# A change to a kernel

A Trainium2 kernel in Tile. Each change is traced through the code before it is run; then its result is given, and at the end why.

## The inputs

From the reference program:

~~~python
D_MODEL = 2048
BATCH = 1
SEQ = 256
DEPTH = 1
GDN_HEADS = 8
GDN_DK = D_MODEL // 16
GDN_DV = D_MODEL // GDN_HEADS
GDN_QK = GDN_HEADS * GDN_DK
GDN_V = GDN_HEADS * GDN_DV
CONV_WIDTH = 4
RET_HEADS = 8
RET_DK = D_MODEL // 16
RET_DV = D_MODEL // RET_HEADS
RET_QK = RET_HEADS * RET_DK
RET_V = RET_HEADS * RET_DV
ROPE_BASE = 10000.0
CHUNK = 64
D_FF = ((8 * D_MODEL // 3 + 255) // 256) * 256
EPS = 1e-6
IN_SPLITS = (2 * GDN_QK + GDN_V, GDN_V, GDN_HEADS, GDN_HEADS,
             RET_QK, RET_QK, RET_V, RET_V, D_MODEL, D_MODEL)
N_IN = sum(IN_SPLITS)
kernel_name = "hybrid_gdn_retention_gated_merge"
_drawn_inputs = setup_inputs
def setup_inputs(seed: int = 0) -> dict:
    key = jax.random.key(seed)
    ks = jax.random.split(key, 16)
    f32 = jnp.float32
    x = jax.random.normal(ks[0], (BATCH, SEQ, D_MODEL), f32)
    norm1_w = 1.0 + 0.02 * jax.random.normal(ks[1], (DEPTH, D_MODEL), f32)
    w_in = jax.random.normal(ks[2], (DEPTH, D_MODEL, N_IN), f32) * D_MODEL ** -0.5
    conv_w = jax.random.normal(ks[3], (DEPTH, CONV_WIDTH, 2 * GDN_QK + GDN_V), f32) * CONV_WIDTH ** -0.5
    a_log = jnp.log(jax.random.uniform(ks[4], (DEPTH, GDN_HEADS), f32, 1.0, 16.0))
    dt = jnp.exp(jax.random.uniform(ks[5], (DEPTH, GDN_HEADS), f32, float(np.log(1e-3)), float(np.log(1e-1))))
    dt_bias = dt + jnp.log(-jnp.expm1(-dt))
    gdn_norm_w = 1.0 + 0.02 * jax.random.normal(ks[6], (DEPTH, GDN_DV), f32)
    ret_norm_w = 1.0 + 0.02 * jax.random.normal(ks[7], (DEPTH, RET_V), f32)
    w_out = jax.random.normal(ks[8], (DEPTH, D_MODEL, D_MODEL), f32) * D_MODEL ** -0.5
    norm2_w = 1.0 + 0.02 * jax.random.normal(ks[9], (DEPTH, D_MODEL), f32)
    w_gate = jax.random.normal(ks[10], (DEPTH, D_MODEL, D_FF), f32) * D_MODEL ** -0.5
    w_up = jax.random.normal(ks[11], (DEPTH, D_MODEL, D_FF), f32) * D_MODEL ** -0.5
    w_down = jax.random.normal(ks[12], (DEPTH, D_FF, D_MODEL), f32) * D_FF ** -0.5
    norm_f_w = 1.0 + 0.02 * jax.random.normal(ks[13], (D_MODEL,), f32)
    return {"x": x, "norm1_w": norm1_w, "w_in": w_in, "conv_w": conv_w, "a_log": a_log,
            "dt_bias": dt_bias, "gdn_norm_w": gdn_norm_w, "ret_norm_w": ret_norm_w,
            "w_out": w_out, "norm2_w": norm2_w, "w_gate": w_gate, "w_up": w_up,
            "w_down": w_down, "norm_f_w": norm_f_w}
def setup_inputs(seed=0):
    import zlib
    import numpy as np
    out = dict(_drawn_inputs(seed))
    spreads = {}
    factors = {'norm1_w': 3.097,
     'gdn_norm_w': 26.863,
     'ret_norm_w': 26.787,
     'norm2_w': 12.971,
     'norm_f_w': 7.703}
    for name, (base, spread) in spreads.items():
        noise = np.random.default_rng([zlib.crc32(name.encode()), seed]).standard_normal(out[name].shape)
        drawn = base * np.exp(spread * noise) if base else spread * noise
        out[name] = __import__('jax').numpy.asarray(drawn.astype(out[name].dtype))
    for name, factor in factors.items():
        out[name] = (out[name] * factor).astype(out[name].dtype)
    return out
~~~

## The kernel

This version passes the check below. Parts that the changes do not touch are left out, as marked.

~~~python
from contextlib import ExitStack
import concourse.bass as bass
import concourse.tile as tile
from concourse import mybir
from concourse._compat import with_exitstack
F32 = mybir.dt.float32
F32R = mybir.dt.float32r
AF = mybir.ActivationFunctionType
ALU = mybir.AluOpType
P = 128
D = 2048
KT = D // P
S = 256
NC = S // P
EPS = 1e-6
# ... lines 16 to 18 left out
NWARM = 10
HOLD, SUMS_AT = 2, 14
EARLY = 28
Q2 = 2
SQ = 4
W_AT0, W_AT, W_TR0, W_TR = 6, 1, 5, 1
PAUSE_M, PAUSE_P = 2, 2
SP_BEFORE, SP_AFTER = 2, 1
SBLK = [(), (2, 3), (2, 3), (3,)]
SPOS = [(), ((7, 7), (16, 8)), ((6, 9), (15, 9)), ((10, 14),)]
SIDE = [(b, i) for b in range(NBLK) for i in SBLK[b]]
# ... lines 30 to 41 stand in the diff
C_MK = C_IC + 32
C_COS = C_MK + 5 * 32
C_SIN = C_COS + S
C_END = C_SIN + S
@with_exitstack
def kernel_body(
    ctx: ExitStack, tc: tile.TileContext,
    xT, wab, wqk, wtm, wsm, wout, wgate, wup, wst, wdown,
    w1, w2, wf, convw, alog, dtb, gnw, rnw, cst, dmat, out,
):
    nc = tc.nc
    V, A_, PE, G = nc.vector, nc.scalar, nc.tensor, nc.gpsimd
    PSUM = bass.MemoryType.PSUM
    con = ctx.enter_context(tc.tile_pool(name="con", bufs=1))
    wts = ctx.enter_context(tc.tile_pool(name="wts", bufs=2))
    act = ctx.enter_context(tc.tile_pool(name="act", bufs=1))
    pp = ctx.enter_context(tc.tile_pool(name="pp", bufs=2, space=PSUM))
    mx = ctx.enter_context(tc.tile_pool(name="mx", bufs=2, space=PSUM))
    sp = ctx.enter_context(tc.tile_pool(name="sp", bufs=4, space=PSUM))
    turns_of = {"unit": 0, "mix": 0}
    sp_free = []
    def ps_sums(name):
        return sp.tile([P, 512], F32, tag="sp", name=name)
# ... lines 65 to 70 left out
    def ps_mix(name):
        if first[0] and unit[0] < EARLY:
            return ps_turn("mix", [("mx", mx), ("pp", pp)], name)
        return ps_turn("mix", [("mx", mx), ("sp", sp)] if sums_away() else [("mx", mx)], name)
    def ps_unit(name):
# ... lines 76 to 80 left out
    def find_free():
        pair = [u[1] == PAIR for u in units]
        sp_free[:] = [not any(pair[max(0, i - SP_AFTER):i + SP_BEFORE]) for i in range(len(units))]
        busy = [i for i, p in enumerate(pair) if p]
        for i in busy:
            if i + 1 < len(units) and any(pair[i + 1:i + 8]):
                for k in range(i, i + 8):
                    sp_free[min(k, len(units) - 1)] = False
    units = []
    loaded = []
    events = {}
    done = [0]
# ... lines 93 to 95 left out
    def wtile(tag, name, dt=F32R):
        bufs = WBUFS[tag]
        if tag in more:
            pool, n = more[tag]
            n[0] += 1
            if n[0] % (bufs + 1) == 0:
                return pool.tile([P, 2048], dt, tag=tag, name=f"{tag}_{name}")
        return wts.tile([P, 2048], dt, tag=tag, name=f"{tag}_{name}", bufs=bufs)
    fetched = []
    def fetch_next(pieces=1):
        i = len(fetched)
        src, n, name, _ = units[i]
        raw = wtile("raw", name, F32)
        fetched.append(raw)
        if n == PAIR:
            fetch_pair(src, raw)
# ... lines 112 to 118 stand in the diff
    split_ins = {}
    def split_part(i, r):
        _, n, name, _ = units[i]
        if len(parts) == i:
            parts.append((wtile("hi", name), wtile("lo", name)))
        hi, lo = parts[i]
        w = fetched[i][:, 256:2048] if n == PAIR else fetched[i]
        ia = A_.activation(hi[:, r], w[:, r], AF.Copy)
        iv = V.tensor_tensor(out=lo[:, r], in0=w[:, r], in1=hi[:, r].bitcast(F32), op=ALU.subtract)
        split_ins[i] = ia.ins, iv.ins
    def load_next(pieces=1):
# ... lines 130 to 132 left out
        if len(parts) == i:
            split_part(i, slice(0, 1792 if units[i][1] == PAIR else units[i][1]))
        loaded.append(parts[i])
    def fetch_pair(src, raw):
        rv = raw.rearrange("p (s n) -> p s n", s=8)
        nc.sync.dma_start(raw[:, 0:1024], src)
        V.tensor_tensor(out=rv[:, 4:6], in0=rv[:, 0:1].to_broadcast([P, 2, 256]), in1=rv[:, 1:3], op=ALU.subtract)
        V.tensor_tensor(out=rv[:, 6], in0=rv[:, 2], in1=rv[:, 4], op=ALU.subtract)
        V.tensor_tensor(out=rv[:, 7], in0=rv[:, 3], in1=rv[:, 6], op=ALU.subtract)
    def after(n, fn):
        events.setdefault(done[0] + n, []).append(fn)
    def chain(gen):
        def step():
            try:
                next(gen)
            except StopIteration:
                return
            after(1, step)
        step()
    def run_units(upto=None):
        while unit[0] < (len(units) if upto is None else upto):
            i = unit[0]
            ahead = i + 1 + (AHEAD if first[0] else AHEAD2)
            while len(fetched) < min(len(units), ahead + FETCH):
                fetch_next()
            while len(loaded) < min(len(units), ahead):
                load_next()
            hi, lo = loaded[i]
            loaded[i] = fetched[i] = parts[i] = None
            unit[0] += 1
            done[0] += 1 if units[i][1] != PAIR or not first[0] else 0
            units[i][3](hi, lo)
            for fn in events.pop(done[0], []):
                fn()
    def flush():
        while events:
            done[0] += 1
            for fn in events.pop(done[0], []):
                fn()
    def feature_major(src, nk, ah, al, name, evac):
        o = []
        def begin():
            o.append(ps_unit(f"ps_{name}")[:, :S])
        def products(hi, lo, k0, k1):
            for k in range(k0, k1):
                PE.matmul(o[0], hi[:, k * P:(k + 1) * P], ah[:, k, :], start=(k == 0), stop=False)
                PE.matmul(o[0], hi[:, k * P:(k + 1) * P], al[:, k, :], start=False, stop=False)
            for k in range(k0, k1):
                PE.matmul(o[0], lo[:, k * P:(k + 1) * P], ah[:, k, :], start=False, stop=(k == nk - 1))
        def compute(hi, lo):
            begin()
            g = nk if unit[0] != 3 or not first[0] else nk // Q2
            for k in range(0, nk, g):
                products(hi, lo, k, k + g)
            evac(o[0])
        compute.steps = begin, products, lambda: evac(o[0])
        units.append((src, nk * P, name, compute))
    def start_pair(before):
        c = [units[i][3].steps for i in range(2)]
        for i in range(2):
            fetched.append(wtile("raw", units[i][2], F32))
            parts.append((wtile("hi", units[i][2]), wtile("lo", units[i][2])))
            loaded.append(parts[i])
        for q in range(4):
            before(q)
            r = slice(512 * q, 512 * q + 512)
            for i in range(2):
                nc.sync.dma_start(fetched[i][:, r], units[i][0][:, r])
                split_part(i, r)
        def both(*_):
            for begin, _, _ in c:
# ... lines 204 to 207 left out
            for _, _, end in c:
                end()
        w = parts[:2]
        units[0] = units[0][:3] + (lambda hi, lo: None,)
        units[1] = units[1][:3] + (both,)
    def token_major(src, uh, ul, name, evac, bank):
        pst = []
        def part(kg):
            def compute(hi, lo):
                if kg == 0:
                    pst.extend(bank(f"ps_{name}_{c}") for c in range(NC))
                for c in range(NC):
                    for j in range(4):
                        k = kg * 4 + j
                        w = hi[:, j * 512:(j + 1) * 512]
                        PE.matmul(pst[c], uh[:, k, c * P:(c + 1) * P], w, start=(k == 0), stop=False)
                        PE.matmul(pst[c], ul[:, k, c * P:(c + 1) * P], w, start=False, stop=False)
                for c in range(NC):
                    for j in range(4):
                        k = kg * 4 + j
                        PE.matmul(pst[c], uh[:, k, c * P:(c + 1) * P], lo[:, j * 512:(j + 1) * 512],
                                  start=False, stop=(k == KT - 1))
                if kg == 3:
                    evac(pst)
# ... lines 232 to 237 stand in the diff
        def lhs(h):
            def a(j, k, c):
                return (ah if h else al)[:, 2 * j + k, c * P:(c + 1) * P]
            def m(j, i):
                return (sh if h else sl)[:, j, i]
            return (
                (lambda j: a(j, 0, 0), 0, 2, 0),
                (lambda j: a(j, 1, 0), 2, 0, 0),
                (lambda j: a(j, 1, 1), 6, 1, 0),
                (lambda j: m(j, 0), 3, 3, 0),
                (lambda j: m(j, 1), 5, 0, 1),
# ... lines 249 to 251 left out
        def part(j):
            def compute(hi, lo):
                if j == 0:
                    T.extend(ps_sums(f"pst_{name}_{i}") for i in range(4))
                for w, h in ((hi, True), (hi, False), (lo, True)):
                    for op, slot, bank, half in lhs(h):
                        PE.matmul(T[bank][:, half * S:(half + 1) * S], op(j), w[:, slot * 256:(slot + 1) * 256],
                                  start=(j == 0 and w is hi and h and half == 0),
                                  stop=(j == KT // 2 - 1 and w is lo), skip_group_check=True)
                if j == KT // 2 - 1:
                    if before:
                        before()
                    finish()
            return compute
        def two(t):
            return t.rearrange("p (a b) -> p a b", a=2)
        def finish():
            Z, s1 = zt(name)
            A_.activation(s1, T[2][:, 0:S], AF.Copy)
            V.tensor_tensor(out=Z[:, 0:2], in0=two(T[0]), in1=s1.unsqueeze(1).to_broadcast([P, 2, S]), op=ALU.add)
            V.tensor_tensor(out=Z[:, 2], in0=T[2][:, S:], in1=Z[:, 1], op=ALU.add)
            V.tensor_tensor(out=Z[:, 3:5], in0=T[3][:, 0:S].unsqueeze(1).to_broadcast([P, 2, S]), in1=Z[:, 1:3],
                            op=ALU.add)
            V.tensor_tensor(out=Z[:, 2:4], in0=two(T[1]), in1=Z[:, 2:4], op=ALU.add)
            then((Z[:, 0:4:3], Z[:, 2:5:2]))
        return [(src[j], PAIR, f"{name}_{j}", part(j)) for j in range(KT // 2)]
    def token_sums(hw, sm, shq, slq):
        A = hw.rearrange("p (a b) t -> p a b t", a=2)
        a11, a21, a12, a22 = A[:, :, 0, 0:P], A[:, :, 0, P:S], A[:, :, 1, 0:P], A[:, :, 1, P:S]
        V.tensor_tensor(out=sm[:, :, 0], in0=a21, in1=a22, op=ALU.add)
        V.tensor_tensor(out=sm[:, :, 2], in0=a21, in1=a11, op=ALU.subtract)
        V.tensor_tensor(out=sm[:, :, 1], in0=sm[:, :, 0], in1=a11, op=ALU.subtract)
        V.tensor_tensor(out=sm[:, :, 3], in0=a12, in1=sm[:, :, 1], op=ALU.subtract)
        def fl4(t):
            return t.rearrange("p a b t -> p (a b t)")
        A_.activation(fl4(shq), fl4(sm), AF.Copy)
        V.tensor_tensor(out=fl4(slq), in0=fl4(sm), in1=fl4(shq).bitcast(F32), op=ALU.subtract)
    def spread(main, other, lead=1, tail=0):
        out, k = [], 0
        span = max(len(main) - lead - tail, 1)
        for i, u in enumerate(main):
            out.append(u)
            upto = min(len(other), max(0, (i + 1 - lead) * len(other) // span)) if i + 1 > lead else 0
            while k < upto:
                out.append(other[k])
                k += 1
        return out + other[k:]
    w1s = con.tile([P, KT], F32, name="w1s")
    cs = con.tile([P, C_END], F32, name="cs")
    ident = cs[:, C_ID:C_ID + P]
    uincl = cs[:, C_U:C_U + P]
    lstr = cs[:, C_L:C_L + P]
    ones = con.tile([P, P], F32, name="ones")
    V.memset(ones, 1.0)
    wz = wts.tile([P, 2048], F32R, tag="lo", name="wz", bufs=WBUFS["lo"])
# ... lines 307 to 311 left out
    mhalf = con.tile([P, 16], F32, name="mhalf")
# ... lines 313 to 315 left out
    def rms_scale(ss, r, name):
        t = con.tile([P, NC], F32, tag="rms_t", name=f"rms_{name}")
        V.tensor_scalar(out=t, in0=ss, scalar1=1.0 / D, scalar2=EPS, op0=ALU.mult, op1=ALU.add)
        G.tensor_tensor(out=r, in0=t, in1=mhalf[:, :NC], op=ALU.pow)
        pb = ps_mix(f"rb_{name}")
        dg = con.tile([P, NC, P], F32, tag="rms_d", name=f"dg_{name}")
        for c in range(NC):
            V.tensor_scalar(out=dg[:, c], in0=ident, scalar1=r[:, c:c + 1], scalar2=None, op0=ALU.mult)
            PE.matmul(pb[:, c * P:(c + 1) * P], ones, dg[:, c], start=True, stop=True)
        return pb
    uh = act.tile([P, KT, S], F32R, tag="a0", name="uh")
    ul = act.tile([P, KT, S], F32R, tag="a1", name="ul")
    xs = act.tile([P, KT, S], F32, tag="a2", name="xs")
    xq = act.tile([P, KT, S], F32, tag="a3", name="xq")
# ... lines 330 to 332 left out
    def t1(name, n=S):
        return mixp.tile([P, 260], F32, tag="t1", name=name, bufs=T1B)[:, :n]
    def t2(name):
        return mixp.tile([P, 512], F32, tag="t2", name=name, bufs=T2B)
    def mt(shape, tag, name, dt=F32):
        return mixp.tile(shape, dt, tag=tag, name=name)
# ... lines 339 to 350 left out
    def z_tiles(name):
        return mt([P, 5, S], "Z", f"Z_{name}"), t1(f"s1_{name}")
    def flat(t):
        return t.rearrange("p a b -> p (a b)")
    def v4(ps, n=P):
        return ps[:, :4 * n].rearrange("p (a b) -> p a b", a=4)
    def cb4(off, n):
        return cs[:, off:off + n].unsqueeze(1).to_broadcast([P, 4, n])
    def conv_unit(b, i, name, dst, then):
        def evac(o):
            if done[0] <= HOLD + 1:
                after(HOLD + 1 - done[0], lambda: finish(o))
            else:
                finish(o)
        def finish(o):
            cb = t1(f"cb_{name}", S + 3)
            G.memset(cb[:, 0:3], 0.0)
            V.tensor_tensor(out=cb[:, 3:], in0=o, in1=rstd_b, op=ALU.mult)
            cv = t1(f"cv_{name}")
            w = cvw[:, b * 8 + i]
            A_.activation(cv, cb[:, 0:S], AF.Copy, scale=w[:, 0:1])
            for j in range(1, 4):
                V.scalar_tensor_tensor(out=cv, in0=cb[:, j:j + S], scalar=w[:, j:j + 1], in1=cv,
                                       op0=ALU.mult, op1=ALU.add)
            sg = t1(f"sg_{name}")
            A_.activation(sg, cv, AF.Sigmoid)
            d = dst()
            V.tensor_tensor(out=d, in0=cv, in1=sg, op=ALU.mult)
            then(d)
# ... lines 380 to 385 left out
    class Merged:
        def __init__(self, part):
            self.part = part
        def __getitem__(self, r):
            _, k, t = r
            return mm[k // (KT // 2)][:, self.part, k % (KT // 2), t]
# ... lines 392 to 399 left out
    def sums_of_u():
        mm["ush"] = act.tile([P, KT // 2, 4, P], F32R, tag="a3", name="ush")
        for q in range(4):
            sa, sv = split_ins[unit[0]]
            with tc.issue_after(sa), tc.issue_after(sv):
                hw = mt([P, 5, S], "Z", f"hw_{q}")[:, 0:4]
                for j in range(4):
                    A_.activation(hw[:, j], xs[:, 4 * q + j], AF.Copy, scale=w1s[:, 4 * q + j:4 * q + j + 1])
                sm = mt([P, NC, 512], "oa", f"sm_{q}").rearrange("p a (b t) -> p a b t", b=4)
# ... lines 409 to 411 left out
    class LateSums:
        def __getitem__(self, r):
            return mm["ush"][r]
    def block(b):
        hs = slice(2 * b, 2 * b + 2)
        T = {}
        def norms(kind, src):
# ... lines 419 to 423 left out
            for p in range(4):
                A_.activation(t1(f"jn_{kind}{b}{p}", P), ps[:, p * P:(p + 1) * P], AF.Square,
                              accum_out=s0[:, p // 2, p % 2:p % 2 + 1])
            ss = mt([P, NC, 2], f"ss{kind}", f"sse_{kind}{b}")
# ... lines 428 to 443 left out
        def head_then(nxt=None, wait=1):
            def then(d):
                if nxt:
                    after(wait, nxt)
            return then
        def triangle():
# ... lines 450 to 539 left out
            vs, qT, at = T["vs"], T["q"], T["at"]
            oa = T["oa"] = mt([P, NC, 512], "oa", f"oa_{b}")
            def two(name, lhs, rhs):
                ps = ps_mix(f"{name}_{b}")
                for h in range(2):
                    PE.matmul(ps[:, h * S:(h + 1) * S], lhs(h), rhs(h), start=True, stop=True)
                return ps
# ... lines 547 to 574 left out
            for c in range(NC):
                for h in range(2):
                    jk = t1(f"jk_{b}_{c}_{h}")
# ... lines 578 to 580 left out
            V.tensor_scalar(out=rqs, in0=T["rq"], scalar1=DK ** -0.5, scalar2=None, op0=ALU.mult)
# ... lines 582 to 593 left out
        def attn():
# ... lines 595 to 604 left out
            at = T["at"] = mt([P, 4, P], "at", f"at_{b}")
# ... lines 606 to 609 left out
        def v_then(h, d):
            def then(vt):
                T[f"vt{h}{d}"] = vt
                if d == 1:
                    after(2 if b == 0 and h == 0 else 1, lambda: v_tokens(h))
            return then
        def v_tokens(h):
# ... lines 617 to 622 left out
            for d in range(2):
                for c in range(NC):
                    PE.transpose(out=pv[:, c * S + d * P:c * S + (d + 1) * P], in_=T[f"vt{h}{d}"][:, c * P:(c + 1) * P],
                                 identity=ident)
# ... lines 627 to 629 left out
        def rot_evac(i):
            def evac(o):
                if i == 0:
                    T["rot"] = mt([P, 4, S], "rv", f"rot_{b}")
                ra = t1(f"ra_{b}_{i}")
                rb_ = t1(f"rb_{b}_{i}")
                V.tensor_tensor(out=ra, in0=o, in1=cosr, op=ALU.mult)
                V.tensor_tensor(out=rb_[0:64], in0=o[64:128], in1=sinr[64:128], op=ALU.mult)
                V.tensor_tensor(out=rb_[64:128], in0=o[0:64], in1=sinr[0:64], op=ALU.mult)
                V.tensor_tensor(out=T["rot"][:, i], in0=ra, in1=rb_, op=ALU.add)
                if i == 3:
                    after(1, scores)
# ... lines 642 to 685 left out
        left = [4]
        def gate_evac(i, which, silu):
            def evac(pst):
                if which + "_done" not in T:
                    after(1, lambda: evac(pst))
                    return
                left[0] -= 1
                if left[0] == 0 and b == NBLK - 1:
                    with tc.high_priority(offset=100):
                        run(pst)
                else:
                    run(pst)
            def run(pst):
                o = T[which]
                for c in range(NC):
                    sg = halves(t2(f"gs_{b}_{i}_{c}"))
# ... lines 702 to 708 left out
                        mm["last"] = V.tensor_tensor(out=halves(T["oa"][:, c]), in0=halves(T["oa"][:, c]),
                                                     in1=halves(T["ob"][:, c]), op=ALU.add).ins
# ... lines 711 to 718 left out
        def merge(j):
# ... lines 720 to 723 left out
            for i in range(2):
                for c in range(NC):
                    f = (2 * j + i) * P
                    PE.transpose(out=ps[:, i * S + c * P:i * S + (c + 1) * P], in_=oa[:, c, f:f + P],
                                 identity=ident)
            if b // 2 not in mm:
                if j == 0:
                    mm["wait"] = flat(mt([P, 5, S], "Z", "wait"))
                A_.activation(mm["wait"][:, 512 * j:512 * j + 512], ps, AF.Copy)
# ... lines 733 to 747 left out
        sides = []
        evacs = [rv_evac] + [gate_evac(i, *g) for i, g in
                             enumerate((("ob", True), ("ob", False), ("oa", True), ("oa", False)))]
        for i, evac in enumerate(evacs):
# ... lines 752 to 754 left out
            else:
                token_major(wtm[MAIN.index((b, i))], uh, ul, f"t{i}" + n,
                            lambda pst, evac=evac: evac([t.rearrange("p (a b) -> p a b", a=2) for t in pst]),
# ... lines 758 to 760 left out
        else:
            src, m, name, compute = units[start]
            units[start] = src, m, name, lambda hi, lo: (compute(hi, lo), prefetch())
        main = units[start:]
        del units[start:]
        return main, sides
    mains, streams = [], []
    for b in range(NBLK):
        main, sides = block(b)
        for i, side in enumerate(sides):
            streams.append((len(mains) + SPOS[b][i][0], SPOS[b][i][1], side))
        mains += main
    for at, over, side in reversed(streams):
# ... lines 774 to 811 left out
        V.tensor_tensor(out=cosr, in0=cosr, in1=rstd_b, op=ALU.mult)
        V.tensor_tensor(out=sinr, in0=sinr, in1=rstd_b, op=ALU.mult)
    def decay():
        V.tensor_tensor(out=wabs, in0=wabs, in1=w1s.unsqueeze(2).to_broadcast([P, KT, 32]), op=ALU.mult)
        pabT = ps_mix("pabT")
        for k in range(KT):
            r = slice(32 * (k % 4), 32 * (k % 4) + 32)
            PE.matmul(pabT[r, 0:S], wabs[:, k], xs[:, k], start=(k < 4), stop=(k >= KT - 4), skip_group_check=True)
        abT = t1("abT")
        V.tensor_copy(abT, pabT[:, 0:S])
        yield
        pab = ps_mix("pab")
        for c in range(NC):
            PE.matmul(pab[:, c * 16:(c + 1) * 16], abT[:, c * P:(c + 1) * P], cs[:, C_IC:C_IC + 16],
# ... lines 826 to 831 left out
        V.tensor_tensor(out=av, in0=ab[:, :, 8:16], in1=dt8.unsqueeze(1).to_broadcast([P, NC, 8]), op=ALU.add)
        A_.activation(beta, ab[:, :, 0:8], AF.Sigmoid)
# ... lines 834 to 838 left out
        A_.activation(tex, tabs, AF.Exp, scale=-1.0)
        tln = mt([P, NC, 8], "tln", "tln")
        A_.activation(tln, tex, AF.Ln, bias=1.0)
        sp = mt([P, NC, 8], "sp", "sp")
        gt = mt([P, NC, 8], "gt", "gt")
        V.scalar_tensor_tensor(out=sp, in0=av, scalar=0.0, in1=tln, op0=ALU.max, op1=ALU.add)
        V.scalar_tensor_tensor(out=gt, in0=sp, scalar=-1.0, in1=ea.unsqueeze(1).to_broadcast([P, NC, 8]),
                               op0=ALU.mult, op1=ALU.mult)
        gflat = gt.rearrange("p c h -> p (c h)")
        yield
        pe_ = ps_mix("pe")
        PE.matmul(pe_[:, 0:16], uincl, gflat, start=True, stop=True)
        PE.matmul(pe_[:, 16:32], lstr, gflat, start=True, stop=True)
        A_.activation(eg.rearrange("p c h -> p (c h)"), pe_[:, 0:16], AF.Exp)
        A_.activation(el.rearrange("p c h -> p (c h)"), pe_[:, 16:32], AF.Exp)
        V.tensor_scalar(out=neg, in0=eg, scalar1=-1.0, scalar2=None, op0=ALU.mult)
        for b in range(NBLK):
            pd = ps_mix(f"pd_{b}")
            lg = v4(t2(f"lg_{b}"))
            for p in range(4):
                c, h = p // 2, 2 * b + p % 2
                V.tensor_scalar(out=lg[:, p], in0=lstr, scalar1=gt[:, c, h:h + 1], scalar2=None, op0=ALU.mult)
                PE.matmul(pd[:, p * P:(p + 1) * P], lg[:, p], uincl, start=True, stop=True)
            A_.activation(flat(Ei[:, b]), pd, AF.Exp)
            V.tensor_tensor(out=Ei[:, b], in0=Ei[:, b], in1=uincl.unsqueeze(1).to_broadcast([P, 4, P]), op=ALU.mult)
    events.setdefault(SUMS_AT, []).append(lambda: chain(sums_of_u()))
    events.setdefault(HOLD + 1, []).insert(0, lambda: (input_norm(), after(1, lambda: chain(decay()))))
    run_units()
    flush()
    mix.__exit__(None, None, None)
    units.clear()
    loaded.clear()
    fetched.clear()
    parts.clear()
    events.clear()
    done[0] = unit[0] = 0
    first[0] = False
    mh, ml = Merged(0), Merged(1)
# ... lines 877 to 883 stand in the diff
        nc.scalar.dma_start(w2s, w2)
        wfs = ffn.tile([P, KT], F32, name="wfs")
        nc.scalar.dma_start(wfs, wf)
        hh = act.tile([P, KT, S], F32R, tag="a0", name="hh")
# ... lines 888 to 1063 stand in the diff
            load_next()
        run_units(MAN0)
# ... lines 1066 to 1078 stand in the diff
    cst = np.zeros((P, C_END), np.float32)
    cst[:, C_ID:C_ID + P] = np.eye(P)
    cst[:, C_U:C_U + P] = i[:, None] <= i[None, :]
    cst[:, C_L:C_L + P] = i[:, None] > i[None, :]
    r, j = (i % 32)[:, None], np.arange(32)[None, :]
    cst[:, C_IC:C_IC + 32] = r == j
    def level(r, j, s):
        return (r // (2 * s) == j // (2 * s)) & ((r // s) % 2 == 1) & ((j // s) % 2 == 0)
    cst[:, C_MK:C_MK + 32] = level(j, r, 1)
    for lv in range(1, 5):
        cst[:, C_MK + 32 * lv:C_MK + 32 * lv + 32] = level(r, j, 1 << lv)
# ... lines 1090 to 1099 left out
    dm = np.concatenate([dm[:, :P, :], dm[:, P:, P:]], axis=2)
    dm = dm.reshape(NBLK, 2, P, 3 * P).transpose(0, 2, 1, 3)
    return cst, np.ascontiguousarray(dm.astype(np.float32))
def kernel(**inputs):
# ... lines 1104 to 1109 left out
    def cols(w, idx):
        k, n = w.shape[0] // P, w.shape[1] // P
        t = w.reshape(k, P, n, P).transpose(2, 1, 0, 3).reshape(n, P, k * P)
        return t if idx is None else t[idx]
    def pairs(ws):
        t = np.stack(ws, axis=1).reshape(KT // 2, 2, P, len(ws), 2, 256)
        t = np.stack([t[:, i, :, :, j] for i, j in ((0, 1), (0, 0), (1, 1), (1, 0))], axis=3)
        return t.transpose(2, 0, 1, 3, 4).reshape(len(ws), KT // 2, P, 1024)
    def groups(w):
        return pairs([w[:, g * P:g * P + 512] for g in SGRP])
# ... lines 1120 to 1135 left out
    conv = a["conv_w"][0].T.reshape(32, P, 4)[sum(gdn, [])].transpose(1, 0, 2)
    cst, dmat = _constants()
    ops = dict(
        xT=x.T.reshape(KT, P, S).transpose(1, 0, 2), wab=wab, wqk=wqk, wtm=wtm, wsm=wsm,
        wout=cols(a["w_out"][0], None), wgate=cols(a["w_gate"][0], STD), wup=cols(a["w_up"][0], STD),
        wst=np.stack([groups(a["w_gate"][0]), groups(a["w_up"][0])], axis=1),
        wdown=cols(a["w_down"][0], None), w1=vec(a["norm1_w"]), w2=vec(a["norm2_w"]), wf=vec(a["norm_f_w"]),
# ... lines 1143 to 1147 left out
    for name, v in ops.items():
        v = np.ascontiguousarray(v)
        arrays[f"in_{name}_dram"] = v
        args.append(nc.dram_tensor(f"in_{name}_dram", v.shape, mybir.dt.from_np(v.dtype), kind="ExternalInput").ap())
    args.append(nc.dram_tensor("out_0_dram", (P, KT, S), F32, kind="ExternalOutput").ap())
# ... lines 1153 to 1156 left out
    return np.ascontiguousarray(o.transpose(2, 1, 0).reshape(1, S, D)).astype(f32, copy=False)
~~~

## The check

Each version is built for the chip and then run in the instruction-level simulator with its race detector on. The run must end, and the outputs must be finite and agree with the reference within bounds. A version can fail by a data race, a semaphore race, a deadlock, NaN or inf, wrong values, a read of memory that it has not written, or a refusal by the build. The simulator fills memory that was never written with NaN and refuses most reads of bytes that still belong to an earlier tile. Tile gives a tile its slot at its first write; tiles of one tag take their slots in the order in which the code first writes them, while other ready work may be reordered; a deadlock over slots is found when the kernel is built.

## Change 1, to the kernel above

~~~diff
--- before.py
+++ after.py
@@ -30,12 +30,15 @@
 MAIN = [(b, i) for b in range(NBLK) for i in range(5) if i not in SBLK[b]]
 MAN0 = 30
 DLY, STEP = 1, 2
-PARTS = [(0, 11, 0), (11, 22, 1), (22, 33, 1), (33, 44, 2)]
-FPOS = [(14, 20), (36, 19), (57, 18), (79, 22)]
-STD = [f for k0, k1, n in PARTS for f in range(k0 + 4 * n, k1)]
-SGRP = [k0 + 4 * g for k0, _, n in PARTS for g in range(n)]
+PARTS = [(0, 3), (3, 6), (6, 9), (9, 11)]
+PLAIN = [0, 2, 5, 8]
+NGRP = 11
+STD = [4 * g + i for g in PLAIN for i in range(4)]
+SGRP = [4 * g for g in range(NGRP) if g not in PLAIN]
+ROW = [(("group", 0), [1]), (("group", 2), [3]), (("down", 0), [4]), (("group", 5), [6]), (("down", 1), [7]),
+       (("group", 8), [9]), (("down", 2), [10]), (("down", 3), [])]
 WBUFS = dict(raw=3, hi=2, lo=2)
-T1B, T2B, F1B = 6, 2, 4
+T1B, T2B = 6, 2
 AHEAD, AHEAD2, FETCH = 1, 2, 1
 C_ID, C_U, C_L = 0, 128, 256
 C_IC = 384
@@ -112,7 +115,10 @@
             return
         for q in range(pieces):
             r = slice(q * n // pieces, (q + 1) * n // pieces)
-            nc.sync.dma_start(raw[:, r], src[:, r])
+            if len(src.shape) == 3:
+                nc.sync.dma_start(raw[:, :n].rearrange("p (f n) -> p f n", f=4), src)
+            else:
+                nc.sync.dma_start(raw[:, r], src[:, r])
             if pieces > 1:
                 split_part(i, r)
     parts = []
@@ -232,6 +238,35 @@
             return compute
         for kg in range(4):
             units.append((src[kg], 2048, f"{name}_{kg}", part(kg)))
+    def token_major_tiles(src, operand, groups, name, evac, bank, by_chunk=False):
+        pst = []
+        def part(i, g):
+            def compute(hi, lo):
+                uh, ul = operand(g)
+                last = i == len(groups) - 1
+                if i == 0:
+                    pst.extend(bank(f"ps_{name}_{c}") for c in range(NC))
+                def products(c, w, x, start, stop):
+                    w = w.rearrange("p (f k n) -> p k f n", f=4, k=4)
+                    for k in range(4):
+                        for q, u in enumerate(x):
+                            PE.matmul(pst[c], u[:, k, c * P:(c + 1) * P], w[:, k],
+                                      start=(start and k == 0 and q == 0), stop=(stop and k == 3))
+                for c in range(NC):
+                    products(c, hi, (uh, ul), i == 0, False)
+                    if by_chunk and last:
+                        products(c, lo, (uh,), False, True)
+                        evac(c, pst[c])
+                if by_chunk and last:
+                    return
+                for c in range(NC):
+                    products(c, lo, (uh,), False, last)
+                if last:
+                    for c in range(NC):
+                        evac(c, pst[c])
+            return compute
+        for i, g in enumerate(groups):
+            units.append((src(g).rearrange("f p n -> p f n"), 2048, f"{name}_{i}", part(i, g)))
     def strassen(src, x, zt, name, then, before=None):
         ah, al, sh, sl = x
         T = []
@@ -877,7 +912,7 @@
     with tc.tile_pool(name="ffn", bufs=1) as ffn:
         for tag in WBUFS:
             more[tag] = ffn, [0]
-        hT = ffn.tile([P, KT, S], F32, name="hT")
+        hT = ffn.tile([P, 24, S], F32, tag="f", name="hT")
         for q in range(2):
             nc.scalar.dma_start(hT[:, 8 * q:8 * q + 8], xT[:, 8 * q:8 * q + 8])
         w2s = ffn.tile([P, KT], F32, name="w2s")
@@ -888,176 +923,161 @@
         hl = act.tile([P, KT, S], F32R, tag="a1", name="hl")
         sh = act.tile([P, KT // 2, 4, P], F32R, tag="a2", name="sh")
         sl = act.tile([P, KT // 2, 4, P], F32R, tag="a3", name="sl")
-        rb2 = ffn.tile([P, S], F32, name="rb2")
+        y = ffn.tile([P, NC, D], F32, name="y")
         rt2 = ffn.tile([P, NC], F32, name="rt2")
-        accs = [ffn.tile([P, S], F32, tag="acc", name="acc0")]
-        def t1(name):
-            return ffn.tile([P, S], F32, tag="t1", name=name, bufs=F1B)
-        squares = []
-        def add_square(acc, src, f, name):
-            if f == 0:
-                A_.activation(acc, src, AF.Square)
-                return
-            s2 = t1(f"s2_{name}")
-            A_.activation(s2, src, AF.Square)
-            if f < KT - 1:
-                V.tensor_tensor(out=acc, in0=acc, in1=s2, op=ALU.add)
-            else:
-                squares[:] = [acc, s2]
-        def token_squares(name):
-            ps = ps_mix(f"ss_{name}")
-            for i, sq in enumerate(squares):
-                for c in range(NC):
-                    PE.matmul(ps[:, c:c + 1], sq[:, c * P:(c + 1) * P], ones[:, 0:1], start=(i + c == 0), stop=(i == 1),
-                              skip_group_check=True)
-            return ps[:, :NC]
-        def norm2():
-            ss = token_squares("n2")
-            def finish():
-                V.tensor_copy(rb2, rms_scale(ss, rt2, "n2")[:, :S])
-            events.setdefault(done[0] + 1, []).insert(0, finish)
+        sq = [ffn.tile([P, NC, 4], F32, name=f"sq{i}") for i in range(2)]
+        def two(t):
+            return t.rearrange("p (a b) -> p a b", a=2)
+        def square(i, c, q, src):
+            junk = ffn.tile([P, 512], F32, tag="jk", name=f"jk{i}_{c}_{q}")
+            A_.activation(junk, src, AF.Square, accum_out=sq[i][:, c, q:q + 1])
+        def rstd(i, r, cs_):
+            n = f"{i}_{cs_.start}"
+            w = cs_.stop - cs_.start
+            t = ffn.tile([P, NC], F32, tag="rq", name=f"rq{n}", bufs=2)[:, :w]
+            V.tensor_reduce(out=t, in_=sq[i][:, cs_], axis=mybir.AxisListType.X, op=ALU.add)
+            V.tensor_scalar(out=t, in0=t, scalar1=1.0 / D, scalar2=EPS, op0=ALU.mult, op1=ALU.add)
+            G.tensor_tensor(out=r[:, cs_], in0=t, in1=mhalf[:, :w], op=ALU.pow)
         def wo_evac(f):
             def evac(o):
                 V.tensor_tensor(out=hT[:, f], in0=o, in1=hT[:, f], op=ALU.add)
                 A_.activation(hh[:, f], hT[:, f], AF.Copy, scale=w2s[:, f:f + 1])
                 V.scalar_tensor_tensor(out=hl[:, f], in0=hT[:, f], scalar=w2s[:, f:f + 1], in1=hh[:, f].bitcast(F32),
                                        op0=ALU.mult, op1=ALU.subtract)
-                add_square(accs[0], hT[:, f], f, f"wo{f}")
-                if f == KT - 1:
-                    after(1, norm2)
-                    after(1, lambda: chain(sums_of_h()))
+                if f % 4 == 3:
+                    after(1, lambda: turn_h(f // 4))
+                    after(2 if f == KT - 1 else 1, lambda: sums_of_h(f // 4))
             return evac
-        def sums_of_h():
-            for q in range(4):
-                hw = ffn.tile([P, 5, S], F32, tag="Z", name=f"hw{q}")[:, 0:4]
+        def turn_h(q):
+            for c in range(NC):
+                ps = ps_mix(f"py_{q}_{c}")
                 for j in range(4):
-                    A_.activation(hw[:, j], hT[:, 4 * q + j], AF.Copy, scale=w2s[:, 4 * q + j:4 * q + j + 1])
-                sm = ffn.tile([P, 2, 4, P], F32, tag="sg", name=f"sm{q}", bufs=2)
-                r = slice(2 * q, 2 * q + 2)
-                token_sums(hw, sm, sh[:, r], sl[:, r])
-                yield
+                    PE.transpose(out=ps[:, j * P:(j + 1) * P], in_=hT[:, 4 * q + j, c * P:(c + 1) * P], identity=ident)
+                A_.activation(y[:, c, 512 * q:512 * q + 512], ps, AF.Copy)
+                square(0, c, q, ps)
+            if q == 3:
+                after(1, lambda: rstd(0, rt2, slice(0, NC)))
+        def sums_of_h(q):
+            hw = ffn.tile([P, 5, S], F32, tag="Z", name=f"hw{q}")[:, 0:4]
+            for j in range(4):
+                A_.activation(hw[:, j], hT[:, 4 * q + j], AF.Copy, scale=w2s[:, 4 * q + j:4 * q + j + 1])
+            sm = ffn.tile([P, 2, 4, P], F32, tag="sg", name=f"sm{q}", bufs=2)
+            r = slice(2 * q, 2 * q + 2)
+            token_sums(hw, sm, sh[:, r], sl[:, r])
         def z_tiles(name):
-            return ffn.tile([P, 5, S], F32, tag="Z", name=f"Z_{name}"), t1(f"s1_{name}")
+            return ffn.tile([P, 5, S], F32, tag="Z", name=f"Z_{name}"), \
+                ffn.tile([P, S], F32, tag="s1", name=f"s1_{name}", bufs=2)
         fhl = {}
-        downs, turns = [0], []
+        downs, turns, turned = [0], [], []
+        part_of = {g: pi for pi, (g0, g1) in enumerate(PARTS) for g in range(g0, g1)}
+        last = len(PARTS) - 1
         def get_f(pi):
             if pi not in fhl:
-                k0, k1, _ = PARTS[pi]
-                fhl[pi] = [ffn.tile([P, k1 - k0, S], F32R, tag=t, name=f"{t}{pi}") for t in ("fh", "fl")]
+                if pi == last:
+                    t = act.tile([P, 16, S], F32R, tag="a3", name=f"f{pi}")
+                else:
+                    t = ffn.tile([P, 24, S], F32R, tag="f", name=f"f{pi}")
+                n = 4 * (PARTS[pi][1] - PARTS[pi][0])
+                fhl[pi] = t[:, :n], t[:, n:2 * n]
             return fhl[pi]
-        def strassen_group(pi, g):
+        def may_turn(g):
+            pi = part_of[g]
+            return sides_left[0] == 0 if pi == last else downs[0] >= pi
+        def run_turns():
+            for g, fn in list(turns):
+                if may_turn(g):
+                    turns.remove((g, fn))
+                    after(1, fn)
+        def group(g):
             H = {}
-            def gate_then(Z):
-                sg = H["sg"] = ffn.tile([P, 4, S], F32, tag="sg", name=f"sg_g{g}", bufs=2)
-                def one(c):
-                    v = sg[:, 2 * c:2 * c + 2]
-                    A_.activation(v, Z[c], AF.Sigmoid, scale=rt2[:, c:c + 1])
-                    V.scalar_tensor_tensor(out=v, in0=Z[c], scalar=rt2[:, c:c + 1], in1=v, op0=ALU.mult, op1=ALU.mult)
-                for c in range(NC):
-                    after(c * STEP, lambda c=c: one(c))
-            def up_then(Z):
-                sg = H["sg"]
-                def one(c):
-                    v = sg[:, 2 * c:2 * c + 2]
-                    V.scalar_tensor_tensor(out=v, in0=Z[c], scalar=rt2[:, c:c + 1], in1=v, op0=ALU.mult, op1=ALU.mult)
-                def end():
-                    if downs[0] >= pi:
-                        turn()
+            def gate(c, z):
+                if c == 0:
+                    H["sg"] = ffn.tile([P, 4, S], F32, tag="sg", name=f"sg_g{g}", bufs=2)
+                v = H["sg"][:, 2 * c:2 * c + 2]
+                A_.activation(v, z, AF.Sigmoid, scale=rt2[:, c:c + 1])
+                V.scalar_tensor_tensor(out=v, in0=z, scalar=rt2[:, c:c + 1], in1=v, op0=ALU.mult, op1=ALU.mult)
+            def up(c, z):
+                v = H["sg"][:, 2 * c:2 * c + 2]
+                V.scalar_tensor_tensor(out=v, in0=z, scalar=rt2[:, c:c + 1], in1=v, op0=ALU.mult, op1=ALU.mult)
+                if c == NC - 1:
+                    if may_turn(g):
+                        after(1, turn)
                     else:
-                        turns.append(turn)
-                for c in range(NC):
-                    after(c * STEP, lambda c=c: one(c))
-                after(1 + STEP, end)
+                        turns.append((g, turn))
             def turn():
-                fh, fl = get_f(pi)
+                fh, fl = get_f(part_of[g])
+                sg = H["sg"].rearrange("p a b -> p (a b)")
                 for m in range(2):
                     ps = ps_unit(f"ptr_g{g}_{m}")
                     for i in range(2):
                         f = (2 * m + i) * P
                         for c in range(NC):
                             PE.transpose(out=ps[:, i * S + c * P:i * S + (c + 1) * P],
-                                         in_=flat(H["sg"][:, 2 * c:2 * c + 2])[:, f:f + P], identity=ident)
-                    j = g - PARTS[pi][0] + 2 * m
+                                         in_=sg[:, 2 * c * S + f:2 * c * S + f + P], identity=ident)
+                    j = 4 * (g - PARTS[part_of[g]][0]) + 2 * m
                     A_.activation(flat(fh[:, j:j + 2]), ps, AF.Copy)
                     V.tensor_tensor(out=flat(fl[:, j:j + 2]), in0=ps, in1=flat(fh[:, j:j + 2]).bitcast(F32),
                                     op=ALU.subtract)
-            x, i = (hh, hl, sh, sl), SGRP.index(g)
-            return (strassen(wst[i, 0], x, z_tiles, f"sg{g}", gate_then) +
-                    strassen(wst[i, 1], x, z_tiles, f"su{g}", up_then))
-        pend = {}
-        def gate_ev(f):
-            def run(o):
-                gs = pend[f] = t1(f"gs{f}")
-                V.tensor_tensor(out=gs, in0=o, in1=rb2, op=ALU.mult)
-                sg = t1(f"sg{f}")
-                A_.activation(sg, gs, AF.Sigmoid)
-                V.tensor_tensor(out=gs, in0=gs, in1=sg, op=ALU.mult)
-            return lambda o: after(DLY, lambda: run(o))
-        def up_ev(pi, f):
-            def run(o):
-                fh, fl = get_f(pi)
-                j = f - PARTS[pi][0]
-                us = t1(f"us{f}")
-                V.tensor_tensor(out=us, in0=o, in1=rb2, op=ALU.mult)
-                V.tensor_tensor(out=us, in0=us, in1=pend.pop(f), op=ALU.mult)
-                A_.activation(fh[:, j], us, AF.Copy)
-                V.tensor_tensor(out=fl[:, j], in0=us, in1=fh[:, j].bitcast(F32), op=ALU.subtract)
-            return lambda o: after(0 if f == PARTS[pi][1] - 1 else DLY, lambda: run(o))
-        def down_ev(pi, f):
-            last = pi == len(PARTS) - 1
-            def run(o):
-                V.tensor_tensor(out=hT[:, f], in0=o, in1=hT[:, f], op=ALU.add)
-                if last:
-                    if f == 0:
-                        accs.append(ffn.tile([P, S], F32, tag="acc", name="acc1"))
-                    add_square(accs[1], hT[:, f], f, f"wd{f}")
-                    A_.activation(hT[:, f], hT[:, f], AF.Copy, scale=wfs[:, f:f + 1])
-                if f == KT - 1:
-                    downs[0] += 1
-                    for fn in turns:
-                        after(1, fn)
-                    turns.clear()
-            return lambda o: after(0 if last and f == KT - 1 else DLY, lambda: run(o))
+                turned.append(g)
+            return gate, up
+        def plain_group(g):
+            i = 4 * PLAIN.index(g)
+            for w, n, fn in zip((wgate, wup), "gu", group(g)):
+                token_major_tiles(lambda q, w=w: w[i:i + 4, :, 512 * q:512 * q + 512],
+                                  lambda q: (hh[:, 4 * q:4 * q + 4], hl[:, 4 * q:4 * q + 4]), range(4), f"w{n}{g}",
+                                  lambda c, ps, fn=fn: after(1 + c, lambda: fn(c, two(ps))), ps_unit)
+        sides_left = [0]
+        def strassen_group(g):
+            def then(fn, up):
+                def run(Z):
+                    for c in range(NC):
+                        after(c * STEP, lambda c=c: fn(c, Z[c]))
+                    if up:
+                        sides_left[0] -= 1
+                        run_turns()
+                return run
+            sides_left[0] += 1
+            i, (gate, up) = SGRP.index(4 * g), group(g)
+            return (strassen(wst[i, 0], (hh, hl, sh, sl), z_tiles, f"sg{g}", then(gate, False)) +
+                    strassen(wst[i, 1], (hh, hl, sh, sl), z_tiles, f"su{g}", then(up, True)))
+        def down(pi):
+            g0, g1 = PARTS[pi]
+            def operand(g):
+                assert g in turned, (g, turned)
+                return tuple(t[:, 4 * (g - g0):4 * (g - g0) + 4] for t in fhl[pi])
+            def evac(q):
+                def add(c, ps):
+                    v = y[:, c, 512 * q:512 * q + 512]
+                    V.tensor_tensor(out=v, in0=ps, in1=v, op=ALU.add)
+                    if pi == last:
+                        square(1, c, q, v)
+                def fn(c, ps):
+                    if pi == last and q == 3:
+                        add(c, ps)
+                        rstd(1, rtf, slice(c, c + 1))
+                        V.tensor_scalar(out=dgf[:, c], in0=ident, scalar1=rtf[:, c:c + 1], scalar2=None, op0=ALU.mult)
+                        return
+                    after(1 + c, lambda: add(c, ps))
+                    if q == 3 and c == NC - 1:
+                        downs[0] += 1
+                        run_turns()
+                return fn
+            for q in range(4):
+                token_major_tiles(lambda g, q=q: wdown[4 * q:4 * q + 4, :, 512 * g:512 * g + 512], operand,
+                                  range(g0, g1), f"wd{pi}_{q}", evac(q), ps_unit, by_chunk=(pi == last and q == 3))
         def listed(make):
             n = len(units)
             make()
             got = units[n:]
             del units[n:]
             return got
+        rtf = ffn.tile([P, NC], F32, name="rtf")
+        dgf = ffn.tile([P, NC, P], F32, name="dgf")
         for f in range(KT):
             feature_major(wout[f], KT, mh, ml, f"wo{f}", wo_evac(f))
-        def plain(pi):
-            k0, k1, n = PARTS[pi]
-            for f in range(k0 + 4 * n, k1):
-                i = STD.index(f)
-                feature_major(wgate[i], KT, hh, hl, f"wg{f}", gate_ev(f))
-                feature_major(wup[i], KT, hh, hl, f"wu{f}", up_ev(pi, f))
-        def down(pi):
-            k0, k1, _ = PARTS[pi]
-            for f in range(KT):
-                def late(f=f):
-                    n = len(units)
-                    feature_major(wdown[f, :, k0 * P:k1 * P], k1 - k0, Late(pi, 0), Late(pi, 1), f"wd{pi}_{f}",
-                                  down_ev(pi, f))
-                late()
-        class Late:
-            def __init__(self, pi, i):
-                self.pi, self.i = pi, i
-            def __getitem__(self, r):
-                return fhl[self.pi][self.i][r]
-        def strassen_groups(pi):
-            k0, _, n = PARTS[pi]
-            return [strassen_group(pi, k0 + 4 * g) for g in range(n)]
-        mains = []
-        for pi in range(len(PARTS)):
-            if pi > 0:
-                mains += listed(lambda: down(pi - 1))
-            mains += listed(lambda: plain(pi))
-        sides = sum((strassen_groups(pi) for pi in range(len(PARTS))), [])
-        for (at, over), side in reversed(list(zip(FPOS, sides))):
-            mains[at:at + over] = spread(mains[at:at + over], side, 0, 0)
-        units.extend(mains)
-        down(len(PARTS) - 1)
+        for (kind, n), sides in ROW:
+            main = listed(lambda: (plain_group if kind == "group" else down)(n))
+            units.extend(spread(main, sum((strassen_group(g) for g in sides), []), 0, 3 if n == last - 1 else 0))
         find_free()
         load_next()
         with tc.issue_after(mm["last"]):
@@ -1066,13 +1086,17 @@
         with tc.manual_schedule(engines={nc.vector.engine}):
             run_units()
             flush()
-        rtf = ffn.tile([P, NC], F32, name="rtf")
-        pb = rms_scale(token_squares("nf"), rtf, "nf")
-        for q in range(8):
-            r = slice(2 * q, 2 * q + 2)
-            V.tensor_tensor(out=hT[:, r], in0=hT[:, r], in1=pb[:, :S].unsqueeze(1).to_broadcast([P, 2, S]),
-                            op=ALU.mult)
-            nc.sync.dma_start(out[:, r], hT[:, r])
+            oT = act.tile([P, KT, S], F32, tag="a2", name="oT")
+            for c in range(NC):
+                for q in range(4):
+                    ps = ps_sums(f"po_{c}_{q}")
+                    for j in range(4):
+                        f = 4 * q + j
+                        PE.matmul(ps[:, j * P:(j + 1) * P], y[:, c, f * P:(f + 1) * P], dgf[:, c], start=True, stop=True)
+                    V.tensor_tensor(out=oT[:, 4 * q:4 * q + 4, c * P:(c + 1) * P], in0=v4(ps),
+                                    in1=wfs[:, 4 * q:4 * q + 4].unsqueeze(2).to_broadcast([P, 4, P]), op=ALU.mult)
+                    nc.sync.dma_start(out[:, 4 * q:4 * q + 4, c * P:(c + 1) * P],
+                                      oT[:, 4 * q:4 * q + 4, c * P:(c + 1) * P])
 def _constants():
     import numpy as np
     i = np.arange(P)
~~~

### Trace

1. The diff, in order.
 - `PARTS`, `PLAIN`, `ROW` now count groups of four feature tiles, and `F1B` goes.
 - `fetch_next` gains a three-dimensional source.
 - `token_major_tiles` is new: two accumulator banks per output and four weight blocks per unit.
 - `hT` grows from 16 to 24 planes under tag `f`. `y`, `sq`, `jk`, `rq`, `s1`, `rtf` and `dgf` are new, while `rb2`, `acc`, `t1`, `fh` and `fl` go.
 - `wo_evac` now starts `turn_h` and `sums_of_h` after every fourth tile.
 - Groups, turns and downs are rescheduled, and the last part takes act tag `a3`.
 - The tail scales through `dgf` matmuls and writes `oT` under `a2`.

2. Group numbering. `PLAIN` is 0, 2, 5, 8, so `SGRP` holds 4 times 1, 3, 4, 6, 7, 9, 10. `ROW` names exactly those seven groups as sides, and `SGRP.index(4 * g)` finds each. For g = 10 the columns run 40*128 to 44*128 = 5632 = `D_FF`. The indices close.

3. Three-dimensional DMA. `wgate[i:i+4, :, 512q:512q+512]` is (4,128,512), rearranged to (128,4,512). The destination `raw[:, :2048]` is viewed as (128,4,512), so shapes match. In `products`, `p (f k n) -> p k f n` gives `w[:, k]` four blocks of 128 columns, 512 outputs or one bank. Partition stays in dim 0. The `pieces > 1` form would issue the whole DMA repeatedly, but the printed calls use one piece. Legal.

4. Are turned operands ready before a down unit? Row 1 is group 2 (8 units) with side 3 (16 units), two sides after each main. The last main at count n evacuates at n+1 and n+2, and its turn fires at n+3. Units n+1 and n+2 are side units, and n+3 is the first unit of down 0, which reads g=0. The g=2 unit comes later. In row 6, span is 12-3 = 9, so the side ends after the ninth main. If that is count n, turn 9 fires at n+1, the up chunks run at n and n+2, and turn 10 fires at n+3. Down 3 starts at n+4 with g=9. Each assertion holds.

5. Can tag `sg`, with two buffers, hold a third live tile? Row 1 holds 2 and 3. Row 2 holds 3 (delayed until `downs` is 1) and 4. Row 3 takes 5 and 6 only once 3 and 4 have turned. Row 4 holds 6 and 7, row 5 holds 8 and 9, and row 6 holds 9 and 10 after 8 turned. Never three.

6. Tag `f`. `hT` is last read by `turn_h(3)` and `sums_of_h(3)`, well before the first turn. f0 holds 12+12 planes, last read by down 0. f1 is first written once `downs[0]` is 1, after those matmuls are traced. f3 in `a3` holds 8+8 planes and is written only with `sides_left` at 0, when the reads of `sl` are traced. No overlap there.

7. PSUM. A plain group keeps two banks over four mains while a turn asks `ps_unit` for two more. The lines of `ps_unit` that choose pools are left out, so this cannot be settled. The ScalarE and VectorE reads of `ps` are legal, and transposes read fp32 `hT` and `sg`.

8. Are `sh` and `sl` free while `wo` still runs? Old `sums_of_h` began only after f = 15, while new `sums_of_h(0)` runs one unit after f = 3. The four `wo` units per step read `mh`, `ml` from `mm[0]`, `mm[1]`, whose tags are in left-out lines. If they lie in `a2`/`a3`, `sh` would wait for the f = 15 matmuls while VectorE, in manual order, stands before the evacuations those need. This is a serious possibility, but it rests on unseen lines.

9. Space per partition, in bytes, inside the ffn pool, beginning with the large tiles.
 - `f`: 24*256*4 = 24576. `y`: 2*2048*4 = 16384.
 - `jk` 2048, `Z` 5120, `sg` 2*4096 = 8192, `s1` 2*1024 = 2048, `dgf` 1024.
 - The extra `raw`, `hi`, `lo` through `more`: 3*8192 = 24576.
 - Small tiles, padded to 32: `w2s` 64, `wfs` 64, `rt2` 32, `sq` 64, `rq` 64, `rtf` 32 = 320.
 Sum: 84288.

10. The pools open beside it. `wts` has 3+2+2 = 7 slots of 8192 = 57344. `act` has four tags of 16384 = 65536. Printed `con` tiles: `cs` has 384+32+160+512 = 1088 columns = 4352; `ones` 512; `rms_d` 1024; `w1s` 64; `mhalf` 64; `rms_t` 32. That is 6048. `rms_scale` still serves the first phase, so `rms_d` stays.

11. Total: 57344 + 65536 + 84288 + 6048 = 213216. The Trainium skill's page SBUF — State Buffer gives 224 KiB less 16 KiB of descriptor scratch, about 208 KiB, or 212992. The printed tiles alone exceed that by 224, and unseen `con` tiles could only add.

12. Does the passing version fit under the same count? Its ffn: `hT` 16384, `fh`+`fl` 2*11264 = 22528, `rb2` 1024, `acc` 1024, `t1` 4096, `Z` 5120, `sg` 8192, extra weights 24576, small 192 = 83136. Total 57344+65536+83136+6048 = 212064, which is 928 under. The change adds 1152: `hT` and parts together +1664, `y`, `jk`, `s1`, `dgf` in place of separate tiles. Check of the difference: (24576+16384) - 38912 = 2048; (2048+2048+1024) - (1024+1024+4096) = -1024; small +128. Net 1152, so the +1664 just written is wrong and the correct part is +2048. The net stands.

13. Tail. `dgf[:, c]` and `rtf` are written in `fn` at q = 3 before the matmuls. `y` columns of chunk c finish through the delayed adds and `flush`. `oT` in `a2` follows the last read of `sh`. The product y-transposed by diag gives feature-major rows scaled per token, and `wfs` scales per feature. Values close.

14. Weighing. Schedule and arithmetic close where visible. The space sum exceeds the limit by a small margin on printed tiles alone, on every schedule; the limit is stated only approximately. The early `sh` write is the second candidate, a deadlock that hangs on unseen tags. The forecast is a refusal by the build for lack of SBUF space.

Verdict before the run: the build refuses it (chance of passing: 35 in 100).

### Result

The version was refused by the build.

~~~text
ValueError: Not enough space for pool "ffn" with 82.3125 kb per partition, max_allocated=0 in MemoryType.SB. There was 81.9375 kb per partition left
  Pool allocated at kernel.py:912
  line 1178, in kernel: kernel_body(tc, *args)
~~~

## Trying a fix

Steps 9 to 11 found it: 84288 bytes are the message's 82.3125 kb, against 81.9375 kb left, 384 bytes over. Halving `s1` frees 1024. Step 8's deadlock is likely hidden behind it: beside `act` no room remains for `mm`, so `sums_of_h` must follow f = 15.

~~~diff
--- before.py
+++ after.py
@@ -947,5 +947,7 @@
                 if f % 4 == 3:
                     after(1, lambda: turn_h(f // 4))
-                    after(2 if f == KT - 1 else 1, lambda: sums_of_h(f // 4))
+                if f == KT - 1:
+                    for q in range(4):
+                        after(1 + q, lambda q=q: sums_of_h(q))
             return evac
         def turn_h(q):
@@ -967,5 +969,5 @@
         def z_tiles(name):
             return ffn.tile([P, 5, S], F32, tag="Z", name=f"Z_{name}"), \
-                ffn.tile([P, S], F32, tag="s1", name=f"s1_{name}", bufs=2)
+                ffn.tile([P, S], F32, tag="s1", name=f"s1_{name}")
         fhl = {}
         downs, turns, turned = [0], [], []
~~~

The pool falls to 83264 bytes, 81.3125 kb, under 81.9375. Each `s1` is read in the same `finish` that writes it, so one slot cannot deadlock. The four sums now come at counts 17 to 20, after the last `wo` matmuls; side units read their planes from counts 18, 21, 24 and 27 or later. The open risk is `ps_unit`, left out: its banks must serve a turn while a plain group holds two. Chance of passing: 66 in 100.

The patched version read memory that it had not written, or went out of bounds.

~~~text
RuntimeError: Attempt to read data for sbuf tensor sq1_8325 (id: 916) accessed memory that's potentially conflicting with
  - jk_3_0_1_8009 (line 369, id: 871)
~~~

### A second try, on top of the first

The space fault is gone and the build ends; another that it hid shows. The message names `sq1`, read while bytes still belong to `jk_3_0_1`, so part of `sq[1]` was never written. Let the last unit of q = 2 in down 3 run at count n. Its `add` is due at n+1 for c = 0 and n+2 for c = 1. Down 3 has two groups, so the last unit of q = 3 is n+2. There `by_chunk` calls `fn` inside the unit, and `run_units` pops the events of n+2 only afterwards. `rstd(1, rtf, slice(c, c + 1))` for c = 1 reads column 2 before `square(1, 1, 2, v)`. The fault is the line `after(1 + c, lambda: add(c, ps))`. Both adds of the last part can come at n+1; delaying the `rstd` of both chunks instead would undo the finish by chunk.

~~~diff
--- before.py
+++ after.py
@@ -1060,5 +1060,5 @@
                         V.tensor_scalar(out=dgf[:, c], in0=ident, scalar1=rtf[:, c:c + 1], scalar2=None, op0=ALU.mult)
                         return
-                    after(1 + c, lambda: add(c, ps))
+                    after(1 if pi == last else 1 + c, lambda: add(c, ps))
                     if q == 3 and c == NC - 1:
                         downs[0] += 1
~~~

At n+1 both q = 2 adds and their squares stand before the unit at n+2, so each `rstd` reads four written columns; q = 0 and 1 are earlier still. The `sq[0]` side is sound already: `turn_h(3)` comes one count before its `rstd`. No tile is added, and the banks are released no later. What remains is the numerical comparison and the tail through `dgf`, whose layout agrees with the reference by the code. Chance of passing: 87 in 100.

The patched version passed the check.

The run confirms the check's verdict in the simulator, with no run on a chip. The last patch cures the unwritten read by moving chunk 1's adds one event earlier; with it goes the stagger of the last down's adds. The first try's step 8 deadlock was guessed from left-out lines, and its "must follow f = 15" is not shown: the 16 `wo` units run in `run_units(MAN0)`, before `manual_schedule` begins. No run tests its later `sums_of_h` alone, and it gives up the sums after every fourth tile. `n == last - 1` also matches group 2; `10 in sides` would be stricter.

## Why change 1 failed

Pools open at one time must fit together in a partition, whatever the schedule. The former pool asked for 83136 bytes and had 768 to spare; the change adds 1152. Dropping `bufs=2` from `s1` cures the refusal, since the tile really takes less space; the price is that consecutive `s1` tiles share one slot.

A second rule covers the read: a callback delayed with `after` is traced only once the unit of its count has been computed, so a reduction called inside that unit comes too early. The former code took its final sum, `token_squares("nf")`, after `flush()`, when no event was pending.

On a chip. The build refuses this version, so no program exists and nothing reaches a chip.

The trace in hindsight. Steps 9 to 12 decided the refusal. Where the printed tiles gave an excess of 224, the true one is 384; the missing 160 lay outside them.
Step 1 calls `rtf` new, but it only moved: the former tail already took it from `ffn`, and step 12 counts it in the old 192.
Step 4, "two sides after each main": `n == last - 1` also matches group 2, so span is 5, all 16 sides end after the fifth main, and count n+1 is already down 0. Its g=2 unit is n+5, after the turn at n+3, so the assertion still holds.
Step 13, "Values close": false, as the first try's run shows. It trusted "the delayed adds and `flush`", but the `rstd` of chunk 1 runs inside a unit, ahead of that unit's events.
Step 7 rested on left-out lines; the patched version leaves those bank requests as they were and passes. Step 8 rested on them too, and its "VectorE, in manual order" is false for these units: `MAN0` is 30, so all 16 `wo` units and their evacuations are traced before `manual_schedule`, where ready work may be reordered. Both tries delay `sums_of_h`.

To carry over. When a change regroups tiles in a nearly full SBUF pool, add every tag times its bufs in bytes, padding included, and compare old and new totals. When a delayed callback feeds a reduction called inside a unit, compare its event count with that unit's.
